# A change to a kernel

A Trainium2 kernel in Tile. Each change is traced through the code before it is run; then its result is given, and at the end why.

## The inputs

From the reference program:

~~~python
D_MODEL = 1024
BATCH = 1
SEQ = 512
DEPTH = 2
N_A_LAYERS = DEPTH // 2
N_B_LAYERS = DEPTH - N_A_LAYERS
HG_EXPAND = 128
HG_HEADS = D_MODEL // HG_EXPAND
HG_DV = D_MODEL // HG_HEADS
HG_CHUNK = 32
ATT_HEAD_DIM = 64
ATT_Q_HEADS = D_MODEL // ATT_HEAD_DIM
ATT_KV_HEADS = 2
ATT_GROUP = ATT_Q_HEADS // ATT_KV_HEADS
WINDOW = 128
D_FF = 2816
CONV_WIDTH = 3
EPS = 1e-6
F32 = jnp.float32
GRID_W = 64
CTX_LEN = 256
N_MIXERS = 4
Q_BLOCK = 128
NORM_EPS = 1e-6
NEG_INF = -1e30
ROPE_BASE = 10000.0
ROPE_DIM = 64
MLA_HEADS = 8
MLA_Q_RANK = 384
MLA_KV_RANK = 256
MLA_NOPE = 128
MLA_ROPE = ROPE_DIM
MLA_V = 128
MLA_WIDTH = MLA_HEADS * MLA_V
HY_WIDTH = D_MODEL
HY_ORDER = 2
HY_SHORT = 3
HY_EMB = 33
HY_BANDS = (HY_EMB - 1) // 2
HY_FILT_HIDDEN = 64
HY_DECAY_TARGET = 1e-2
HY_FAST_DECAY = 0.3
HY_SLOW_DECAY = 1.5
SWA_Q_HEADS = 16
SWA_KV_HEADS = 4
SWA_GROUP = SWA_Q_HEADS // SWA_KV_HEADS
SWA_HEAD_DIM = ROPE_DIM
SWA_WINDOW = 128
SWA_WIDTH = SWA_Q_HEADS * SWA_HEAD_DIM
def setup_inputs(seed=0):
    out = dict(first_inputs(seed))
    for name, value in second_inputs(seed + 1).items():
        if name != "x":
            out[name + "_2"] = value
    return out
def setup_inputs(seed=0):
    import zlib
    import numpy as np
    out = dict(_drawn_inputs(seed))
    spreads = {}
    factors = {'hg_norm': 2.819,
     'hg_lb_logits': 6.912,
     'hg_out_norm': 4.362,
     'kv_norm': 8.0,
     'attn_norm': 8.0,
     'attn_sinks': 2.993,
     'ffn_norm': 3.039,
     'ffn_conv_b': 4.276,
     'final_norm': 2.858,
     'ctx_2': 7.584,
     'c_ctx_2': 3.128,
     'norm_g_2': 8.0,
     'ada_b_2': 7.149,
     'final_g_2': 2.801,
     'mla_q_norm_g_2': 8.0,
     'mla_kv_norm_g_2': 8.0,
     'mla_w_uq_2': 3.449,
     'hy_conv_b_2': 8.0,
     'hy_filt_freq_2': 8.0}
    for name, (base, spread) in spreads.items():
        noise = np.random.default_rng([zlib.crc32(name.encode()), seed]).standard_normal(out[name].shape)
        drawn = base * np.exp(spread * noise) if base else spread * noise
        out[name] = __import__('jax').numpy.asarray(drawn.astype(out[name].dtype))
    for name, factor in factors.items():
        out[name] = (out[name] * factor).astype(out[name].dtype)
    return out
~~~

## The kernel

This version passes the check below. Parts that the changes do not touch are left out, as marked.

~~~python
import math
from contextlib import ExitStack, contextmanager
import numpy as np
import concourse.bacc as bacc
import concourse.bass as bass
import concourse.tile as tile
from concourse import mybir
from concourse.bass_utils import run_bass_kernel_spmd
F32 = mybir.dt.float32
F32R = mybir.dt.float32r
I32 = mybir.dt.int32
U8 = mybir.dt.uint8
AF = mybir.ActivationFunctionType
ALU = mybir.AluOpType
AX = mybir.AxisListType
PSUM = bass.MemoryType.PSUM
P = 128
T = 512
D = 1024
KD = D // P
NT = T // P
EPS = 1e-6
DFF = 2816
NFF = DFF // P
HFF = NFF // 2
WU = 1024
class Vecs:
    def __init__(self):
        self.cols = []
        self.at = {}
        self.n = 0
    def add(self, name, v):
        v = np.asarray(v).reshape(-1)
        k = v.size // P
        self.at[name] = (self.n, k)
        self.cols.append(v.reshape(k, P).T)
        self.n += k
def w_feat(w):
    k, n = w.shape
    return np.ascontiguousarray(w.reshape(k // P, P, n // P, P).transpose(2, 1, 0, 3)).reshape(n // P, P, k)
def w_tok(w, cols, kper):
    k, n = w.shape
    a = w.reshape(k // P // kper, kper, P, n // cols, cols).transpose(3, 0, 2, 1, 4)
    return np.ascontiguousarray(a).reshape(n // cols, k // P // kper, P, kper * cols)
def x_feat(x):
    t, d = x.shape
    return np.ascontiguousarray(x.T.reshape(d // P, P, t).transpose(1, 0, 2))
def layout(inp):
    a = {}
    g = {k: np.asarray(v) for k, v in inp.items()}
    vec = Vecs()
    a["xT"] = x_feat(g["x"][0])
    w = g["hg_w_in"][0]
    a["hg_q"] = w_feat(w[:, :D])
    a["hg_f"] = w_feat(w[:, D : 2 * D])
    a["hg_i"] = w_tok(w[:, 2 * D : 3 * D], 512, 2)
    a["hg_g"] = w_tok(w[:, 3 * D :], 512, 2)
    a["hg_o"] = w_feat(g["hg_w_out"][0])
    vec.add("hg_norm", g["hg_norm"])
    vec.add("lb0", g["hg_lb_logits"][0])
    vec.add("lb1", g["hg_lb_logits"][1])
    vec.add("hg_on", g["hg_out_norm"])
    for l in range(2):
        up = g["ffn_w_up"][l]
        a[f"up{l}"] = np.stack([w_feat(up[:, :DFF]), w_feat(up[:, DFF:])], 1)
        dn = g["ffn_w_down"][l]
        a[f"dn{l}"] = np.stack([w_feat(dn[: DFF // 2]), w_feat(dn[DFF // 2 :])])
        vec.add(f"ffn_norm{l}", g["ffn_norm"][l])
        for j in range(3):
            vec.add(f"cw{l}{j}", g["ffn_conv_w"][l, j])
        vec.add(f"cb{l}", g["ffn_conv_b"][l])
    perm = np.concatenate([np.r_[64 * j : 64 * j + 64, 512 + 64 * j : 576 + 64 * j] for j in range(8)])
    a["wk"] = w_feat(g["w_kv"][:, :P])
    a["wv"] = w_feat(g["w_kv"][:, P:])
    a["wq"] = w_feat(g["attn_w_q"][0][:, perm])
    a["wo"] = w_feat(g["attn_w_o"][0][perm, :])
    vec.add("kv_norm", g["kv_norm"])
    vec.add("attn_norm", g["attn_norm"])
    a["sinks"] = np.ascontiguousarray(np.broadcast_to(g["attn_sinks"], (P, 16)))
    qi = np.arange(P)[:, None] + P
    dist = qi - np.arange(2 * P)[None, :]
    slopes = 2.0 ** (-8.0 * np.arange(1, 17) / 16)
    bias = np.where((dist >= 0) & (dist < 128), -8.0 * slopes[:, None, None] * dist, -1e30)
    a["alibi"] = np.ascontiguousarray(bias.transpose(1, 0, 2).astype(np.float32))
    aw = g["ada_w_2"].reshape(2, KD, P, 3, D)
    a["ada"] = np.ascontiguousarray(aw.transpose(0, 3, 1, 2, 4))
# ... lines 87 to 105 left out
    ukn = w_feat(uk[:, :, :P].reshape(256, 1024))
    ukv = w_tok(uk[:, :, P:].reshape(256, 1024), 256, 2)[:, 0]
    a["m_q"] = np.concatenate([uqn[0::2], uqn[1::2]], 2)
    a["m_k"] = np.concatenate([uqr, ukn[0::2], ukn[1::2]], 2)
# ... lines 110 to 112 left out
    inv = 10000.0 ** (-np.arange(n, dtype=np.float64) / n)
    tt = np.arange(T)
    ang = np.concatenate([(tt // 64)[:, None] * inv, (tt % 64)[:, None] * inv], 1)
    pi_ = np.arange(P)
    sgn = np.where(pi_ % 64 < 32, -1.0, 1.0)
# ... lines 118 to 131 left out
    feat = np.concatenate([tpos, np.cos(bands * wpos), -np.sin(bands * wpos)], 1)
    order = np.r_[0:T:2, 1:T:2]
    a["hf_x"] = np.ascontiguousarray(feat[order].T.astype(np.float32))
    a["hf_w0"] = g["hy_filt_w_in_2"][0]
    wh = g["hy_filt_w_hid_2"][0]
    a["hf_w1"] = wh[0]
    a["hf_w2"] = np.concatenate([wh[1], wh[1]], 1)
    fb = np.concatenate([g["hy_filt_b_2"][0], g["hy_filt_freq_2"][0]], 0).T
    a["hf_bf"] = np.concatenate([fb, fb], 0)
# ... lines 141 to 154 left out
    for b in (1, 2, 4, 8, 16, 32, 64):
        ms.append((s // (2 * b) == t // (2 * b)) & (s % (2 * b) < b) & (t % (2 * b) >= b))
    a["masks"] = np.ascontiguousarray(np.stack(ms, 1).astype(np.uint8)).view(np.int32)
    a["ident"] = np.eye(P, dtype=np.float32)
    return a, vec.at
def build(nc, tc, a, vat, out, ctx, stop=None):
    def pool(name, space=None):
        if space is None:
            return ctx.enter_context(tc.tile_pool(name=name, bufs=1))
        return ctx.enter_context(tc.tile_pool(name=name, bufs=1, space=space))
    cp = pool("const")
    sp = pool("sb")
    dp = ctx.enter_context(tc.tile_pool(name="dram", bufs=1, space=bass.MemoryType.DRAM))
    phase = [None, None, None]
    cnt = [0]
    BUFS = dict(xh=8, xl=8, raw=3, whi=3, wlo=3)
    def sb(tag, n=512, dt=F32, bufs=None):
        cnt[0] += 1
        if tag in ("t", "sq", "sqt", "rb"):
            b = phase[2][tag]
            if isinstance(b, tuple):
                tag, b = b
            return phase[0].tile([P, n], dt, name=f"{tag}_{cnt[0]}", tag=tag, bufs=b)
        return sp.tile([P, n], dt, name=f"{tag}_{cnt[0]}", tag=tag, bufs=bufs or BUFS[tag])
    def pt(tag, n=512, dt=F32, bufs=1):
        cnt[0] += 1
        return phase[0].tile([P, n], dt, name=f"{tag}_{cnt[0]}", tag=tag, bufs=bufs)
    def ppair(bufs):
        return pt("ph", 512, F32R, bufs), pt("pl", 512, F32R, bufs)
    @contextmanager
    def in_phase(name, **banks):
        with tc.tile_pool(name=name, bufs=1, reuse_waits="tile") as p_:
            with tc.tile_pool(name=name + "_ps", bufs=1, space=PSUM, reuse_waits="tile") as q_:
                phase[:] = p_, q_, dict(dict(t=6, sq=2, sqt=2, rb=1), **banks)
                yield
    fill = [None]
    @contextmanager
    def filler(name):
        with tc.tile_pool(name=name, bufs=1, reuse_waits="tile") as p_:
            fill[0] = p_
            yield
    def fl(tag, n=512, dt=F32, bufs=1):
        cnt[0] += 1
        return fill[0].tile([P, n], dt, name=f"{tag}_{cnt[0]}", tag=tag, bufs=bufs)
    def small(n=4):
        cnt[0] += 1
        return sp.tile([P, n], F32, name=f"sm_{cnt[0]}", tag=f"sm{n}", bufs=24)
    def ps(tag="acc", n=512):
        cnt[0] += 1
        return phase[1].tile([P, n], F32, name=f"{tag}_{cnt[0]}", tag=tag, bufs=phase[2][tag])
    def const(name, shape, dt=F32):
        t = cp.tile(shape, dt, name=name)
        nc.sync.dma_start(t, a[name])
        return t
    vec = const("vec", list(a["vec"].shape))
    def vcol(name, k=0):
        o, n = vat[name]
        return vec[:, o + k : o + k + 1]
    def vall(name):
        o, n = vat[name]
        return vec[:, o : o + n]
    h = []
    for k in range(KD):
        t_ = cp.tile([P, T], F32, name=f"h{k}")
        nc.scalar.dma_start(t_, a["xT"][:, k, :])
        h.append(t_)
    ones = cp.tile([P, P], F32, name="ones")
    nc.gpsimd.memset(ones, 1.0)
    def wload(src, n):
        raw = sb("raw", WU)
        nc.sync.dma_start(raw[:, :n], src)
        hi = sb("whi", WU, F32R)
        nc.scalar.copy(hi[:, :n], raw[:, :n])
        lo = sb("wlo", WU, F32R)
        nc.vector.tensor_sub(lo[:, :n], raw[:, :n], hi[:, :n].bitcast(F32))
        return hi, lo
    def mm3(dst, wh, wl, xh, xl, first, last):
        nc.tensor.matmul(dst, wh, xh, start=first, stop=False)
        nc.tensor.matmul(dst, wh, xl, start=False, stop=False)
        nc.tensor.matmul(dst, wl, xh, start=False, stop=last)
    def proj_feat(src, xs):
        ks = len(xs)
        acc = ps()
        parts = -(-ks * P // WU)
        per = -(-ks // parts)
        for k0 in range(0, ks, per):
            k1 = min(ks, k0 + per)
            wh, wl = wload(src[:, k0 * P : k1 * P], (k1 - k0) * P)
            for k in range(k0, k1):
                c = slice((k - k0) * P, (k - k0 + 1) * P)
                mm3(acc, wh[:, c], wl[:, c], xs[k][0], xs[k][1], k == 0, k == ks - 1)
        return acc
    def proj_tok(src, half):
        accs = [ps() for _ in range(NT)]
        for kk in range(KD // 2):
            wh, wl = wload(src[half, kk], 1024)
            for j in range(2):
                k = 2 * kk + j
                c = slice(j * 512, (j + 1) * 512)
                for t_ in range(NT):
                    s = slice(t_ * P, (t_ + 1) * P)
                    xh, xl = xs[k]
                    nc.tensor.matmul(accs[t_], xh[:, s], wh[:, c], start=k == 0, stop=False)
                    nc.tensor.matmul(accs[t_], xl[:, s], wh[:, c], start=False, stop=False)
                    nc.tensor.matmul(accs[t_], xh[:, s], wl[:, c], start=False, stop=k == KD - 1)
        return accs
    def split(src, scale=None, dst=None):
        hi, lo = dst or (sb("xh", 512, F32R), sb("xl", 512, F32R))
        if scale is None:
            nc.scalar.copy(hi, src)
            nc.vector.tensor_sub(lo, src, hi.bitcast(F32))
        else:
            nc.scalar.activation(hi, src, AF.Copy, scale=scale)
            nc.vector.scalar_tensor_tensor(lo, src, scale, hi.bitcast(F32), ALU.mult, ALU.subtract)
        return hi, lo
    def rsqrt(dst, x, n):
        y = small(n)
        nc.vector.tensor_scalar(y.bitcast(I32), x.bitcast(I32), 1, None, ALU.logical_shift_right)
        nc.vector.tensor_scalar(y.bitcast(I32), y.bitcast(I32), -1, 0x5F3759DF, ALU.mult, ALU.add)
        for i in range(3):
            u = small(n)
            nc.vector.scalar_tensor_tensor(u, y, -0.5, x, ALU.mult, ALU.mult)
            nc.vector.tensor_mul(u, u, y)
            o = dst if i == 2 else small(n)
            nc.vector.scalar_tensor_tensor(o, u, 1.5, y, ALU.add, ALU.mult)
            y = o
    def sumsq(tiles, scales=None, n=T, tag="sq"):
        acc = sb(tag)[:, :n]
        for k, t_ in enumerate(tiles):
            q = sb("sqt")[:, :n] if k else acc
            nc.scalar.activation(q, t_, AF.Square, scale=1.0 if scales is None else scales[k])
            if k:
                nc.vector.tensor_add(acc, acc, q)
        return acc
    def tok_sums(acc, nt=NT):
        s = ps("aux0")
        for c in range(nt):
            nc.tensor.matmul(s[:, c : c + 1], acc[:, c * P : (c + 1) * P], ones[:, 0:1], start=True, stop=True)
        return s
    def bcast(rt, nt=NT):
        b = ps("aux0")
        for c in range(nt):
            dg = sb("dg", P, bufs=4)
            nc.vector.tensor_scalar(dg, ident, rt[:, c : c + 1], None, ALU.mult)
            nc.tensor.matmul(b[:, c * P : (c + 1) * P], ones, dg, start=True, stop=True)
        r = sb("rb")
        nc.vector.tensor_copy(r[:, : nt * P], b[:, : nt * P])
        return r
    def transpose4(dst, srcs):
        for c, src in enumerate(srcs):
            nc.tensor.transpose(dst[:, c * P : (c + 1) * P], src, ident)
    def rms_rt(acc, n=D, nt=NT):
        s = tok_sums(acc, nt)
        v = small(nt)
        nc.vector.tensor_scalar(v, s[:, :nt], 1.0 / n, EPS, ALU.mult, ALU.add)
        rt = small(nt)
        rsqrt(rt, v, nt)
        return rt
    def rms_stats(tiles, n=D):
        rt = rms_rt(sumsq(tiles), n)
        return rt, bcast(rt)
    def add_h(n, acc):
        nc.vector.tensor_add(h[n], h[n], acc)
    def finish():
        for k in range(KD):
            nc.sync.dma_start(out[:, k, :], h[k])
    with in_phase("hgrn", acc=4, aux0=2, aux1=2):
        xs = [split(h[k], vcol("hg_norm", k)) for k in range(KD)]
        v0 = proj_tok(a["hg_i"], 0)
        ident = const("ident", [P, P])
        masks = const("masks", [P, 8, P // 4], I32).bitcast(U8)
        rt, rb = rms_stats(h)
        rts = small()
        nc.vector.tensor_scalar(rts, rt, 128.0**-0.5, None, ALU.mult)
        lb = cp.tile([P, 4, KD], F32, name="lb")
        l0, oml = lb[:, 0], lb[:, 1]
        e0, e1 = lb[:, 2], lb[:, 3]
        nc.vector.tensor_tensor(e0, vall("lb0"), vall("lb1"), ALU.subtract)
        nc.scalar.activation(l0, e0, AF.Sigmoid)
        nc.scalar.activation(oml, e0, AF.Sigmoid, scale=-1.0)
        v = [[None] * 2 for _ in range(NT)]
        for half in range(2):
            accs = proj_tok(a["hg_i"], half) if half else v0
            for t_ in range(NT):
                v[t_][half] = pt("ph", bufs=11)
                nc.vector.tensor_scalar(v[t_][half], accs[t_], rts[:, t_ : t_ + 1], None, ALU.mult)
        fg = []
        for n in range(KD):
            acc = proj_feat(a["hg_f"][n], xs)
            u = sb("t")
            nc.vector.tensor_mul(u, acc, rb)
            s = sb("t")
            nc.scalar.activation(s, u, AF.Sigmoid)
            f = pt("hT", bufs=8)
            nc.vector.tensor_scalar(f, s, oml[:, n : n + 1], l0[:, n : n + 1], ALU.mult, ALU.add)
            fg.append(f)
        sg = [[None] * 2 for _ in range(NT)]
        for half in range(2):
            accs = proj_tok(a["hg_g"], half)
            for t_ in range(NT):
                sg[t_][half] = pt("pl", bufs=11)
                nc.scalar.activation(sg[t_][half], accs[t_], AF.Silu, scale=rt[:, t_ : t_ + 1])
        SD = [pt(f"SD{i}").rearrange("p (c t) -> p c t", c=NT) for i in range(3)]
        for t_ in SD:
            nc.gpsimd.memset(t_, 0.0)
        zs = []
        for n in range(KD):
            acc = proj_feat(a["hg_q"][n], xs)
            u = sb("t")
            nc.vector.tensor_mul(u, acc, rb)
            Q = pt("hQ", bufs=3)
            nc.scalar.activation(Q, u, AF.Silu)
            Tt = fg[n]
            K = pt("hK", bufs=3)
            nc.vector.tensor_scalar(K, Tt, -1.0, 1.0, ALU.mult, ALU.add)
            S = SD[n % 3]
            So = pt("hS", 512, bufs=3)
            S1 = pt("hS1", 256, bufs=3)
            def diag(m):
                sc = ps(f"aux{n % 2}")
                for c in range(NT):
                    cs = slice(c * P, (c + 1) * P)
                    nc.tensor.matmul(sc[:, cs], K[:, cs], Q[:, cs], start=True, stop=True)
                nc.vector.copy_predicated(S, masks[:, m : m + 1, :].broadcast_to([P, NT, P]), sc.rearrange("p (c t) -> p c t", c=NT))
            diag(0)
            nc.vector.tensor_mul(Q, Q, Tt)
            b = 1
            m = 1
            while b < T:
                if b <= 64:
                    diag(m)
                    m += 1
                elif b == 128:
                    sc = ps(f"aux{n % 2}")
                    for j in range(2):
                        ks = slice(2 * j * P, (2 * j + 1) * P)
                        qs = slice((2 * j + 1) * P, (2 * j + 2) * P)
                        nc.tensor.matmul(sc[:, j * P : (j + 1) * P], K[:, ks], Q[:, qs], start=True, stop=True)
                    nc.scalar.copy(S1, sc[:, :256])
                else:
                    sc = ps(f"aux{n % 2}")
                    for j in range(2):
                        nc.tensor.matmul(sc[:, j * 256 : (j + 1) * 256], K[:, j * P : (j + 1) * P], Q[:, 256:], start=True, stop=True)
                    nc.scalar.copy(So, sc)
                nb = T // b
                if nb > 2:
                    tv = Tt.rearrange("p (n two b) -> p n two b", two=2, b=b)
                    qv = Q.rearrange("p (n two b) -> p n two b", two=2, b=b)
                    kv = K.rearrange("p (n two b) -> p n two b", two=2, b=b)
                    nc.vector.tensor_mul(qv[:, :, 1, :], qv[:, :, 1, :], tv[:, :, 0, 0:1].broadcast_to([P, nb // 2, b]))
                    nc.vector.tensor_mul(kv[:, :, 0, :], kv[:, :, 0, :], tv[:, :, 1, 0:1].broadcast_to([P, nb // 2, b]))
                    nc.vector.tensor_mul(tv[:, :, 0, 0], tv[:, :, 0, 0], tv[:, :, 1, 0])
                b *= 2
            o = ps(f"aux{n % 2}")
            half, cc = n // 4, slice((n % 4) * P, (n % 4 + 1) * P)
            for tt in range(NT):
                for sc_ in range(tt + 1):
                    if sc_ == tt:
                        blk = S[:, tt, :]
                    elif tt - sc_ == 1 and tt % 2 == 1:
                        blk = S1[:, (sc_ // 2) * P : (sc_ // 2 + 1) * P]
                    else:
                        o0 = sc_ * 256 + (tt - 2) * P
                        blk = So[:, o0 : o0 + P]
                    nc.tensor.matmul(o[:, tt * P : (tt + 1) * P], blk, v[sc_][half][:, cc], start=sc_ == 0, stop=sc_ == tt)
            ss = small()
            junk = pt(f"z{n % 2}", bufs=1)
            for tt in range(NT):
                nc.scalar.activation(junk[:, tt * P : (tt + 1) * P], o[:, tt * P : (tt + 1) * P], AF.Square, accum_out=ss[:, tt : tt + 1])
            vv = small()
            nc.vector.tensor_scalar(vv, ss, 1.0 / P, EPS, ALU.mult, ALU.add)
            ro = small()
            rsqrt(ro, vv, NT)
            z = pt(f"z{n % 2}", bufs=1)
            zt = ps(f"aux{n % 2}")
            for tt in range(NT):
                cs = slice(tt * P, (tt + 1) * P)
                nc.vector.scalar_tensor_tensor(z[:, cs], o[:, cs], ro[:, tt : tt + 1], sg[tt][half][:, cc], ALU.mult, ALU.mult)
                nc.tensor.transpose(zt[:, cs], z[:, cs], ident)
            zs.append(split(zt, vcol("hg_on"), ppair(11)))
        for n in range(KD):
            acc = proj_feat(a["hg_o"][n], zs)
            add_h(n, acc)
    if stop == "A":
        return finish()
    def ffn(l, filler=iter(())):
        rt, rb = rms_stats(h)
        xs = [split(h[k], vcol(f"ffn_norm{l}", k)) for k in range(KD)]
        for half in range(2):
            prods = []
            for j in range(HFF):
                n = half * HFF + j
                acc = proj_feat(a[f"up{l}"][n, 0], xs)
                g = sb("t")
                nc.vector.tensor_mul(g, acc, rb)
                c = sb("t")
                nc.scalar.activation(c, g, AF.Identity, bias=vcol(f"cb{l}", n), scale=vcol(f"cw{l}2", n))
                for d in (1, 2):
                    nc.vector.scalar_tensor_tensor(c[:, d:], g[:, : T - d], vcol(f"cw{l}{2 - d}", n), c[:, d:], ALU.mult, ALU.add)
                nc.scalar.activation(c, c, AF.Silu)
                nc.vector.tensor_mul(c, c, rb)
                acc = proj_feat(a[f"up{l}"][n, 1], xs)
                p = g
                nc.vector.tensor_mul(p, acc, c)
                prods.append(split(p, None, ppair(11)))
                next(filler, None)
                next(filler, None)
            for n in range(KD):
                acc = proj_feat(a[f"dn{l}"][half, n], prods)
                add_h(n, acc)
                next(filler, None)
        for _ in filler:
            pass
    def ada(l, third, vecs, res):
        accs = [fl("aacc", D, bufs=2) for _ in vecs]
        for k in range(KD):
            raw = fl("araw", D, bufs=2)
            nc.sync.dma_start(raw, a["ada"][l, third, k])
            for acc, v_ in zip(accs, vecs):
                if k == 0:
                    nc.vector.tensor_scalar(acc, raw, v_[:, k : k + 1], None, ALU.mult)
                else:
                    nc.vector.scalar_tensor_tensor(acc, raw, v_[:, k : k + 1], acc, ALU.mult, ALU.add)
            yield
        for acc in accs:
            sp_ = ps("aux0")
            for j in range(KD):
                nc.tensor.matmul(sp_[:, j : j + 1], acc[:, j * P : (j + 1) * P], ones[:, 0:1], start=True, stop=True)
            cnt[0] += 1
            o = cp.tile([P, KD], F32, name=f"ada_{cnt[0]}")
            nc.vector.tensor_add(o, sp_[:, :KD], vall(f"ada_b{l}")[:, third * KD : (third + 1) * KD])
            res.append(o)
    def gains(l, sc):
        cnt[0] += 1
        o = cp.tile([P, KD], F32, name=f"gain_{cnt[0]}")
        nc.vector.scalar_tensor_tensor(o, sc, 1.0, vall(f"norm_g{l}"), ALU.add, ALU.mult)
        return o
    def modulated(x, gain, rb, shift, n=T, dst=None):
        hi, lo = dst or (sb("xh", 512, F32R), sb("xl", 512, F32R))
        t_ = sb("t")[:, :n]
        nc.vector.scalar_tensor_tensor(t_, x, gain, rb[:, :n], ALU.mult, ALU.mult)
        nc.scalar.activation(hi[:, :n], t_, AF.Identity, bias=shift)
        nc.vector.scalar_tensor_tensor(lo[:, :n], t_, shift, hi[:, :n].bitcast(F32), ALU.add, ALU.subtract)
        return hi, lo
    mods = {}
    def ada_all():
        sv = [cp.tile([P, KD], F32, name=f"silu_c{i}") for i in range(2)]
        nc.scalar.activation(sv[0], vall("c"), AF.Silu)
        nc.scalar.activation(sv[1], vall("cc"), AF.Silu)
        for l in range(2):
            for third in range(3):
                mods[l, third] = []
                yield from ada(l, third, sv if l == 0 and third < 2 else sv[:1], mods[l, third])
    with in_phase("ffn0", acc=6, aux0=2), filler("ada"):
        ffn(0, ada_all())
    (shift, shift_c), (scale, scale_c), (gate_y,) = (mods[0, i] for i in range(3))
    (shift1,), (scale1,), (gate1,) = (mods[1, i] for i in range(3))
    if stop == "B":
        return finish()
    with in_phase("swa", acc=4, aux0=2, aux1=2):
        rt, rb = rms_stats(h)
        big = [pt(f"big{i}", KD * T, F32R).rearrange("p (j t) -> p j t", j=KD) for i in range(2)]
        xkv = [split(h[k], vcol("kv_norm", k), (big[0][:, k], big[1][:, k])) for k in range(KD)]
# ... lines 518 to 521 left out
        acc = proj_feat(a["wk"][0], xkv)
        kT = pt("kT")
        nc.vector.tensor_mul(kT, acc, rb)
        acc = proj_feat(a["wv"][0], xkv)
        vT = sb("t")
        nc.vector.tensor_mul(vT, acc, rb)
        vps = ps("aux1")
        transpose4(vps, [vT[:, c * P : (c + 1) * P] for c in range(NT)])
        vtok = pt("vtok")
        nc.scalar.copy(vtok, vps)
        xs = [split(h[k], vcol("attn_norm", k)) for k in range(KD)]
        oh, ol = [pt(f"big{i}", KD * T, F32R).rearrange("p (j t) -> p j t", j=KD) for i in range(2)]
        for G in range(2):
            qT = []
            for j in range(4 * G, 4 * G + 4):
                acc = proj_feat(a["wq"][j], xs)
                q = pt("qT", bufs=6)
                nc.vector.tensor_mul(q, acc, rb)
                qT.append(q)
            for c in range(NT):
                cq = slice(c * P, (c + 1) * P)
                ns = 1 if c == 0 else 2
                w = ns * P
                s0 = (c + 1) * P - w
                opv = ps("aux1")
                for kv in range(2):
                    r = slice(64 * kv, 64 * kv + 64)
                    m = small()
                    e = []
                    for pr in range(2):
                        sc = ps("aux0")
                        for i in range(2):
                            j = 2 * pr + i
                            hd = 8 * kv + 4 * G + j
                            sl = slice(i * 256, i * 256 + w)
                            nc.tensor.matmul(sc[:, sl], qT[j][r, cq], kT[r, s0 : s0 + w], start=True, stop=True)
                            et = pt("e", 256, bufs=8)
                            nc.vector.tensor_tensor_reduce(et[:, :w], sc[:, sl], alibi[:, hd, 256 - w :], 0.125, sinks[:, hd : hd + 1], ALU.add, ALU.max, m[:, j : j + 1])
                            e.append(et)
                    h0 = 8 * kv + 4 * G
                    nm = small()
                    nc.vector.tensor_scalar(nm, m, -1.0, None, ALU.mult)
# ... lines 564 to 568 left out
                    for j in range(4):
                        nc.scalar.activation(e[j][:, :w], e[j][:, :w], AF.Exp, bias=nm[:, j : j + 1], accum_out=den[:, j : j + 1])
                    rd = small()
                    nc.vector.tensor_add(den, den, es)
# ... lines 573 to 575 left out
                    for b in range(ns):
                        tp = ps("aux1")
                        transpose4(tp, [e[j][:, b * P : (b + 1) * P] for j in range(4)])
                        pT = pt("pT", bufs=4)
                        nc.scalar.copy(pT, tp)
                        st = s0 // P + b
                        nc.tensor.matmul(opv[r, :], vtok[:, st * P + 64 * kv : st * P + 64 * kv + 64], pT, start=b == 0, stop=b == ns - 1)
                o_h, o_l = oh[:, 4 * G : 4 * G + 4, cq], ol[:, 4 * G : 4 * G + 4, cq]
                ov = opv.rearrange("p (j t) -> p j t", j=4)
                nc.scalar.copy(o_h, ov)
                nc.vector.tensor_sub(o_l, ov, o_h.bitcast(F32))
        os_ = [(oh[:, j, :], ol[:, j, :]) for j in range(KD)]
# ... lines 588 to 592 left out
    spec = dp.tile([2, 4, 2, P, 1024], F32, name="spec")
    def dft_tables(which, get):
        res = []
        for i in which:
            raw = sb("raw", WU)
            nc.sync.dma_start(raw[:, :512], a["dft"][i])
            th, tl = get("th", 512, F32R, len(which)), get("tl", 512, F32R, len(which))
            split(raw[:, :512], None, (th, tl))
            res.append([x.rearrange("p (t f) -> p t f", t=2) for x in (th, tl)])
        return res
    def dft(o, tab, xh, xl):
        th, tl = tab
        for ft in range(2):
            fs = slice(ft * P, (ft + 1) * P)
            for t_ in range(2):
                mm3(o[:, ft * 256 : ft * 256 + 256], th[:, t_, fs], tl[:, t_, fs], xh[:, t_], xl[:, t_], t_ == 0, t_ == 1)
    def filters():
        tabs = dft_tables((0, 1, 2, 3), fl)
        x = fl("fko", 1024, bufs=2)[:, :512]
        nc.sync.dma_start(x[:33, :], a["hf_x"])
        ws = []
        for i in range(3):
            w_ = fl(f"hw{i}", P if i == 2 else 64)
            nc.sync.dma_start(w_[: 33 if i == 0 else 64, :], a[f"hf_w{i}"])
            ws.append(w_)
        bf = fl("hbf", 6)
        nc.sync.dma_start(bf, a["hf_bf"])
        fbs = fl("hfbs", 3)
        nc.vector.tensor_mul(fbs, bf[:, 3:6], bf[:, 0:3])
        MAGIC = 12582912.0
        C1 = 6.28125
        C2 = float(np.float32(2 * math.pi - C1))
        C3 = float(2 * math.pi - C1 - float(np.float32(2 * math.pi - C1)))
        yield
        for i in range(3):
            kk, m = (33 if i == 0 else 64), (P if i == 2 else 64)
            o = ps("aux0")
            nc.tensor.matmul(o[:m, :], ws[i][:kk, :m], x[:kk, :], start=True, stop=True)
            arg, n_ = fl("fh", 1024)[:, :512], fl("fo", 1024)[:, :512]
            ar, nr = arg[:m, :], n_[:m, :]
# ... lines 633 to 639 left out
            nc.scalar.activation(x[:m, :], ar, AF.Sin)
            yield
        hd, hh = fl("hd", 512, F32R), fl("fob", 512, F32R)
        nc.scalar.copy(hd[:64, :], x[:64, :])
        nc.scalar.copy(hh[64:, :], x[64:, :])
        nc.vector.tensor_sub(hd[64:, :], x[64:, :], hh[64:, :].bitcast(F32))
        for ch in range(4):
            dec = fl("dec", 1024)
            nc.sync.dma_start(dec, a["hf_dec"][ch])
            for o_ in range(2):
                wr = fl("hwo", 512)
                nc.sync.dma_start(wr, a["hf_wo"][o_, ch])
                for pm in range(2):
                    w_ = fl("hwc", 256)
                    nc.vector.tensor_tensor(w_, wr[:, :256], wr[:, 256:], ALU.subtract if pm else ALU.add)
                    w2h, w2l = fl("hwh", 256, F32R), fl("hwl", 256, F32R)
                    split(w_, None, (w2h, w2l))
                    fh, fo = fl("fh", 1024, F32R), fl("fo", 1024, F32R)
                    for hf in range(2):
                        o = ps("aux1")
                        for t_ in range(2):
                            ts_ = slice((2 * hf + t_) * P, (2 * hf + t_ + 1) * P)
                            os = o[:, t_ * 256 : t_ * 256 + 256]
                            nc.tensor.matmul(os, hd[:, ts_], w2h, start=True, stop=False)
                            nc.tensor.matmul(os, hd[:, ts_], w2l, start=False, stop=True)
                        hs = slice(hf * 512, hf * 512 + 512)
                        v_ = fl("fv", 512)
                        nc.vector.tensor_mul(v_, o, dec[:, hs])
                        split(v_, None, (fh[:, hs], fo[:, hs]))
                    f4, o4 = (x_.rearrange("p (e t c) -> p e t c", e=2, t=2) for x_ in (fh, fo))
                    pe_, po_ = ps("aux0"), ps("aux0")
                    dft(pe_, tabs[2 * pm], f4[:, 0], o4[:, 0])
                    dft(po_, tabs[2 * pm + 1], f4[:, 1], o4[:, 1])
                    ob = fl("fob", 512)
                    nc.scalar.copy(ob, po_)
                    ko = fl("fko", 1024, bufs=2)
                    nc.vector.tensor_add(ko[:, :512], pe_, ob)
                    if pm:
                        nc.vector.tensor_tensor(ko[:, 512:], ob, pe_, ALU.subtract)
                    else:
                        nc.vector.tensor_tensor(ko[:, 512:], pe_, ob, ALU.subtract)
                    nc.sync.dma_start(spec[o_, ch, pm], ko)
                    yield
    with in_phase("ffn1", acc=4, aux0=2, aux1=2, t=5), filler("filt"):
        ffn(1, filters())
    if stop == "D":
        return finish()
    with in_phase("mla", rb=2, acc=2, aux0=1, sc=2, tp=1):
        A = gains(0, scale)
        Ac = gains(0, scale_c)
        AF_ = cp.tile([P, KD], F32, name="AF_")
        nc.vector.tensor_mul(AF_, A, vall("final_norm"))
        NC = 256
        NK = T + NC
        ctx_ = []
        for k in range(0, KD, 2):
            t_ = sb("t")
            nc.sync.dma_start(t_.rearrange("p (k t) -> p k t", k=2), a["ctxT"][:, k : k + 2])
            ctx_ += [t_[:, :NC], t_[:, NC:]]
# ... lines 699 to 702 left out
        for k in range(KD):
            o0 = (k % 2) * NC
            dst = cb[k // 2][:, o0 : o0 + NC], cb[4 + k // 2][:, o0 : o0 + NC]
            xc.append(modulated(ctx_[k], Ac[:, k : k + 1], rbc, shift_c[:, k : k + 1], NC, dst))
        s1 = sumsq(h)
        s2 = sumsq(h, [vcol("final_norm", k) for k in range(KD)])
# ... lines 709 to 711 left out
        nc.vector.tensor_mul(m2, r1, r1)
        nc.vector.tensor_mul(m2, m2, sp2[:, :NT])
        nc.vector.tensor_scalar(m2, m2, 1.0 / D, EPS, ALU.mult, ALU.add)
        r2 = small()
# ... lines 716 to 719 left out
        xs = [modulated(h[k], AF_[:, k : k + 1], rb12, shift[:, k : k + 1]) for k in range(KD)]
# ... lines 721 to 723 left out
        nc.sync.dma_start(rope, a["rope"])
        def two(src):
            wh, wl = wload(src, D)
            oc, ox = ps(), ps()
            for o, xx, n in ((oc, xc, NC), (ox, xs, T)):
                for k in range(KD):
                    cs = slice(k * P, (k + 1) * P)
                    mm3(o[:, :n], wh[:, cs], wl[:, cs], xx[k][0][:, :n], xx[k][1][:, :n], k == 0, k == KD - 1)
            return oc, ox
        lat, sq = [], [None, None]
# ... lines 734 to 748 left out
        def swapped(o):
            x_ = sb("t")
            for qd in range(4):
                nc.scalar.copy(x_[32 * qd : 32 * qd + 32, :], o[32 * (qd ^ 1) : 32 * (qd ^ 1) + 32, :])
            return x_
        def roped(dst, o, ct, st):
            x_ = swapped(o)
            nc.vector.tensor_mul(dst, o, ct)
            nc.vector.tensor_mul(x_, x_, st)
            nc.vector.tensor_add(dst, dst, x_)
# ... lines 759 to 776 left out
        for n in range(KD):
# ... lines 778 to 781 left out
            if n == 1:
# ... lines 783 to 786 left out
                nc.vector.tensor_mul(sinq, rope[:, 1], rbq)
        def mmk(o, wh, wl, w0, xx, cols):
            for k in range(len(xx)):
                cs = slice(w0 + k * P, w0 + (k + 1) * P)
                mm3(o, wh[:, cs], wl[:, cs], xx[k][0][:, cols], xx[k][1][:, cols], k == 0, k == len(xx) - 1)
# ... lines 792 to 829 left out
        SCALE = 192.0**-0.5
        zs = []
# ... lines 832 to 836 left out
                o = ps("aux0")
                for c in range(NT):
                    cs = slice(c * P, (c + 1) * P)
                    sc = ps("sc", 1024)
# ... lines 841 to 874 left out
    with in_phase("hyena", acc=2, aux0=1, tr=1, f=3, inv=1, sq=("ob", 1), sqt=("pmv", 1), t=2):
        A1 = gains(1, scale1)
        rt, rb = rms_stats(h)
        xs = [modulated(h[k], A1[:, k : k + 1], rb, shift1[:, k : k + 1]) for k in range(KD)]
        tabs = dft_tables((0, 1, 2, 3, 4, 5), pt)
        inv_tabs = [tabs[4], tabs[5], tabs[1], tabs[3]]
        def conv_proj(n):
            acc = proj_feat(a["hy_in"][n], xs)
            c = pt("x", bufs=6)
            nc.scalar.activation(c, acc, AF.Identity, bias=vcol("hb", n), scale=vcol("hw1", n))
            nc.vector.scalar_tensor_tensor(c[:, 1:], acc[:, : T - 1], vcol("hw0", n), c[:, 1:], ALU.mult, ALU.add)
            nc.vector.scalar_tensor_tensor(c[:, : T - 1], acc[:, 1:], vcol("hw2", n), c[:, : T - 1], ALU.mult, ALU.add)
            return c
        def long_conv(o_, ch, z):
# ... lines 889 to 899 left out
            Z = []
# ... lines 901 to 972 left out
        rt, rb = rms_stats(h)
# ... lines 974 to 976 left out
def trace(nc, a, vat, out, stop=None):
    with tile.TileContext(nc) as tc:
        with ExitStack() as ctx:
            build(nc, tc, a, vat, out, ctx, stop)
def kernel(**inputs):
    arrays, vat = layout(inputs)
    nc = bacc.Bacc("TRN2", target_bir_lowering=False, num_devices=1)
    aps = {}
    for name, v in arrays.items():
        aps[name] = nc.dram_tensor(f"in_{name}", v.shape, mybir.dt.from_np(v.dtype), kind="ExternalInput").ap()
    out = nc.dram_tensor("out_y", (P, KD, T), F32, kind="ExternalOutput").ap()
    trace(nc, aps, vat, out)
    r = run_bass_kernel_spmd(nc, [{f"in_{n}": v for n, v in arrays.items()}], core_ids=[0])
    y = np.asarray(r.results[0]["out_y"])
    return np.ascontiguousarray(y.transpose(2, 1, 0)).reshape(1, T, D)
~~~

## The check

Each version is built for the chip and then run in the instruction-level simulator with its race detector on. The run must end, and the outputs must be finite and agree with the reference within bounds. A version can fail by a data race, a semaphore race, a deadlock, NaN or inf, wrong values, a read of memory that it has not written, or a refusal by the build. The simulator fills memory that was never written with NaN and refuses most reads of bytes that still belong to an earlier tile. Tile gives a tile its slot at its first write; tiles of one tag take their slots in the order in which the code first writes them, while other ready work may be reordered; a deadlock over slots is found when the kernel is built. The race detector takes semaphore waits and drains, with what follows from them, as order. Queue order serves between TensorE's matmuls and transposes, except in the row-tile case below; on another engine it does not order a compute instruction's write after an earlier compute instruction's read, whatever the distance. It also counts as data races, when nothing orders them, two engines on one PSUM bank and 32-partition quadrant, reads included; two matmuls from different row tiles of one tiling mode into one bank and quadrant; and two Pool instructions in which different Q7 cores both read or both write the same 16 partitions, the cores being counted from each operand's start partition. A wait on an engine's compute instruction covers its earlier compute instructions. Most reads of SBUF or PSUM bytes last written under another tensor's name are refused, padding included.

## Change 1, to the kernel above

~~~diff
--- before.py
+++ after.py
@@ -53,8 +53,10 @@
     w = g["hg_w_in"][0]
     a["hg_q"] = w_feat(w[:, :D])
     a["hg_f"] = w_feat(w[:, D : 2 * D])
-    a["hg_i"] = w_tok(w[:, 2 * D : 3 * D], 512, 2)
-    a["hg_g"] = w_tok(w[:, 3 * D :], 512, 2)
+    a["hg_i0"] = w_tok(w[:, 2 * D : 2 * D + 512], 512, 2)
+    a["hg_g0"] = w_tok(w[:, 3 * D : 3 * D + 512], 512, 2)
+    a["hg_i1"] = w_tok(w[:, 2 * D + 512 : 3 * D], 256, 4)
+    a["hg_g1"] = w_tok(w[:, 3 * D + 512 :], 256, 4)
     a["hg_o"] = w_feat(g["hg_w_out"][0])
     vec.add("hg_norm", g["hg_norm"])
     vec.add("lb0", g["hg_lb_logits"][0])
@@ -244,10 +246,24 @@
                 c = slice((k - k0) * P, (k - k0 + 1) * P)
                 mm3(acc, wh[:, c], wl[:, c], xs[k][0], xs[k][1], k == 0, k == ks - 1)
         return acc
-    def proj_tok(src, half):
-        accs = [ps() for _ in range(NT)]
+    def proj_tok_q(src, xs):
+        for qt in range(2):
+            ws = [wload(src[qt, i], 1024) for i in range(2)]
+            for t_ in range(NT):
+                s = slice(t_ * P, (t_ + 1) * P)
+                acc = ps()
+                for k in range(KD):
+                    wh, wl = ws[k // 4]
+                    c = slice((k % 4) * 256, (k % 4 + 1) * 256)
+                    xh, xl = xs[k]
+                    nc.tensor.matmul(acc[:, :256], xh[:, s], wh[:, c], start=k == 0, stop=False)
+                    nc.tensor.matmul(acc[:, :256], xl[:, s], wh[:, c], start=False, stop=False)
+                    nc.tensor.matmul(acc[:, :256], xh[:, s], wl[:, c], start=False, stop=k == KD - 1)
+                yield qt, t_, acc[:, :256]
+    def proj_tok(src, xs, tags):
+        accs = [ps(tg) for tg in tags]
         for kk in range(KD // 2):
-            wh, wl = wload(src[half, kk], 1024)
+            wh, wl = wload(src[0, kk], 1024)
             for j in range(2):
                 k = 2 * kk + j
                 c = slice(j * 512, (j + 1) * 512)
@@ -318,9 +334,11 @@
     def finish():
         for k in range(KD):
             nc.sync.dma_start(out[:, k, :], h[k])
-    with in_phase("hgrn", acc=4, aux0=2, aux1=2):
+    with in_phase("hgrn", acc=2, aux0=2, aux1=2, aux2=2, sq=1):
         xs = [split(h[k], vcol("hg_norm", k)) for k in range(KD)]
-        v0 = proj_tok(a["hg_i"], 0)
+        TOKA = ("aux0", "aux0", "aux1", "aux1")
+        TOKB = ("aux2", "aux2", "acc", "acc")
+        v0 = proj_tok(a["hg_i0"], xs, TOKA)
         ident = const("ident", [P, P])
         masks = const("masks", [P, 8, P // 4], I32).bitcast(U8)
         rt, rb = rms_stats(h)
@@ -333,66 +351,83 @@
         nc.scalar.activation(l0, e0, AF.Sigmoid)
         nc.scalar.activation(oml, e0, AF.Sigmoid, scale=-1.0)
         v = [[None] * 2 for _ in range(NT)]
-        for half in range(2):
-            accs = proj_tok(a["hg_i"], half) if half else v0
+        def values(accs):
             for t_ in range(NT):
-                v[t_][half] = pt("ph", bufs=11)
-                nc.vector.tensor_scalar(v[t_][half], accs[t_], rts[:, t_ : t_ + 1], None, ALU.mult)
+                v[t_][0] = pt("ph", bufs=11)
+                nc.scalar.activation(v[t_][0], accs[t_], AF.Copy, scale=rts[:, t_ : t_ + 1])
+        sg = [[None] * 2 for _ in range(NT)]
+        def gates(accs):
+            for t_ in range(NT):
+                sg[t_][0] = pt("pl", bufs=11)
+                nc.scalar.activation(sg[t_][0], accs[t_], AF.Silu, scale=rt[:, t_ : t_ + 1])
+        def second_half(dst, src, tag, func, r_):
+            for qt, t_, acc in proj_tok_q(src, xs):
+                if qt == 0:
+                    dst[t_][1] = pt(tag, bufs=11)
+                nc.scalar.activation(dst[t_][1][:, qt * 256 : qt * 256 + 256], acc, func, scale=r_[:, t_ : t_ + 1])
+        values(v0)
         fg = []
         for n in range(KD):
             acc = proj_feat(a["hg_f"][n], xs)
             u = sb("t")
             nc.vector.tensor_mul(u, acc, rb)
-            s = sb("t")
-            nc.scalar.activation(s, u, AF.Sigmoid)
+            nc.scalar.activation(u, u, AF.Sigmoid)
             f = pt("hT", bufs=8)
-            nc.vector.tensor_scalar(f, s, oml[:, n : n + 1], l0[:, n : n + 1], ALU.mult, ALU.add)
+            nc.vector.tensor_scalar(f, u, oml[:, n : n + 1], l0[:, n : n + 1], ALU.mult, ALU.add)
             fg.append(f)
-        sg = [[None] * 2 for _ in range(NT)]
-        for half in range(2):
-            accs = proj_tok(a["hg_g"], half)
-            for t_ in range(NT):
-                sg[t_][half] = pt("pl", bufs=11)
-                nc.scalar.activation(sg[t_][half], accs[t_], AF.Silu, scale=rt[:, t_ : t_ + 1])
-        SD = [pt(f"SD{i}").rearrange("p (c t) -> p c t", c=NT) for i in range(3)]
-        for t_ in SD:
-            nc.gpsimd.memset(t_, 0.0)
-        zs = []
-        for n in range(KD):
+        gates(proj_tok(a["hg_g0"], xs, TOKB))
+        def queries(n):
             acc = proj_feat(a["hg_q"][n], xs)
             u = sb("t")
             nc.vector.tensor_mul(u, acc, rb)
             Q = pt("hQ", bufs=3)
             nc.scalar.activation(Q, u, AF.Silu)
+            return Q
+        SD = [pt(f"SD{i}").rearrange("p (c t) -> p c t", c=NT) for i in range(3)]
+        for t_ in SD:
+            nc.gpsimd.memset(t_, 0.0)
+        zs = []
+        Qs = {0: queries(0), 1: queries(1)}
+        for n in range(KD):
+            if n + 2 < KD:
+                Qs[n + 2] = queries(n + 2)
+            aux = f"aux{n % 3}"
+            Q = Qs.pop(n)
             Tt = fg[n]
             K = pt("hK", bufs=3)
-            nc.vector.tensor_scalar(K, Tt, -1.0, 1.0, ALU.mult, ALU.add)
+            nc.scalar.activation(K, Tt, AF.Identity, bias=ones[:, 0:1], scale=-1.0)
             S = SD[n % 3]
             So = pt("hS", 512, bufs=3)
             S1 = pt("hS1", 256, bufs=3)
-            def diag(m):
-                sc = ps(f"aux{n % 2}")
+            def diag():
+                sc = ps(aux)
                 for c in range(NT):
                     cs = slice(c * P, (c + 1) * P)
                     nc.tensor.matmul(sc[:, cs], K[:, cs], Q[:, cs], start=True, stop=True)
-                nc.vector.copy_predicated(S, masks[:, m : m + 1, :].broadcast_to([P, NT, P]), sc.rearrange("p (c t) -> p c t", c=NT))
-            diag(0)
+                return sc.rearrange("p (c t) -> p c t", c=NT)
+            def masked(m):
+                nc.vector.copy_predicated(S, masks[:, m : m + 1, :].broadcast_to([P, NT, P]), diag())
+            masked(0)
             nc.vector.tensor_mul(Q, Q, Tt)
             b = 1
             m = 1
             while b < T:
-                if b <= 64:
-                    diag(m)
+                if b <= 16:
+                    masked(m)
                     m += 1
+                elif b <= 64:
+                    sc = diag()
+                    for r0 in range(0, P, 2 * b):
+                        nc.scalar.copy(S[r0 : r0 + b, :, r0 + b : r0 + 2 * b], sc[r0 : r0 + b, :, r0 + b : r0 + 2 * b])
                 elif b == 128:
-                    sc = ps(f"aux{n % 2}")
+                    sc = ps(aux)
                     for j in range(2):
                         ks = slice(2 * j * P, (2 * j + 1) * P)
                         qs = slice((2 * j + 1) * P, (2 * j + 2) * P)
                         nc.tensor.matmul(sc[:, j * P : (j + 1) * P], K[:, ks], Q[:, qs], start=True, stop=True)
                     nc.scalar.copy(S1, sc[:, :256])
                 else:
-                    sc = ps(f"aux{n % 2}")
+                    sc = ps(aux)
                     for j in range(2):
                         nc.tensor.matmul(sc[:, j * 256 : (j + 1) * 256], K[:, j * P : (j + 1) * P], Q[:, 256:], start=True, stop=True)
                     nc.scalar.copy(So, sc)
@@ -401,11 +436,15 @@
                     tv = Tt.rearrange("p (n two b) -> p n two b", two=2, b=b)
                     qv = Q.rearrange("p (n two b) -> p n two b", two=2, b=b)
                     kv = K.rearrange("p (n two b) -> p n two b", two=2, b=b)
-                    nc.vector.tensor_mul(qv[:, :, 1, :], qv[:, :, 1, :], tv[:, :, 0, 0:1].broadcast_to([P, nb // 2, b]))
-                    nc.vector.tensor_mul(kv[:, :, 0, :], kv[:, :, 0, :], tv[:, :, 1, 0:1].broadcast_to([P, nb // 2, b]))
-                    nc.vector.tensor_mul(tv[:, :, 0, 0], tv[:, :, 0, 0], tv[:, :, 1, 0])
+                    if b == 128:
+                        nc.vector.tensor_scalar(qv[:, 1, 1, :], qv[:, 1, 1, :], tv[:, 1, 0, 0:1], None, ALU.mult)
+                        nc.vector.tensor_scalar(kv[:, 0, 0, :], kv[:, 0, 0, :], tv[:, 0, 1, 0:1], None, ALU.mult)
+                    else:
+                        nc.vector.tensor_mul(qv[:, :, 1, :], qv[:, :, 1, :], tv[:, :, 0, 0:1].broadcast_to([P, nb // 2, b]))
+                        nc.vector.tensor_mul(kv[:, :, 0, :], kv[:, :, 0, :], tv[:, :, 1, 0:1].broadcast_to([P, nb // 2, b]))
+                        nc.vector.tensor_mul(tv[:, :, 0, 0], tv[:, :, 0, 0], tv[:, :, 1, 0])
                 b *= 2
-            o = ps(f"aux{n % 2}")
+            o = ps(aux)
             half, cc = n // 4, slice((n % 4) * P, (n % 4 + 1) * P)
             for tt in range(NT):
                 for sc_ in range(tt + 1):
@@ -418,20 +457,24 @@
                         blk = So[:, o0 : o0 + P]
                     nc.tensor.matmul(o[:, tt * P : (tt + 1) * P], blk, v[sc_][half][:, cc], start=sc_ == 0, stop=sc_ == tt)
             ss = small()
-            junk = pt(f"z{n % 2}", bufs=1)
+            z = pt(f"z{n % 3}")
             for tt in range(NT):
-                nc.scalar.activation(junk[:, tt * P : (tt + 1) * P], o[:, tt * P : (tt + 1) * P], AF.Square, accum_out=ss[:, tt : tt + 1])
+                nc.scalar.activation(z[:, tt * P : (tt + 1) * P], o[:, tt * P : (tt + 1) * P], AF.Square, accum_out=ss[:, tt : tt + 1])
             vv = small()
             nc.vector.tensor_scalar(vv, ss, 1.0 / P, EPS, ALU.mult, ALU.add)
             ro = small()
             rsqrt(ro, vv, NT)
-            z = pt(f"z{n % 2}", bufs=1)
-            zt = ps(f"aux{n % 2}")
+            z = pt(f"z{n % 3}")
+            zt = ps(aux)
             for tt in range(NT):
                 cs = slice(tt * P, (tt + 1) * P)
                 nc.vector.scalar_tensor_tensor(z[:, cs], o[:, cs], ro[:, tt : tt + 1], sg[tt][half][:, cc], ALU.mult, ALU.mult)
                 nc.tensor.transpose(zt[:, cs], z[:, cs], ident)
             zs.append(split(zt, vcol("hg_on"), ppair(11)))
+            if n == 1:
+                second_half(v, a["hg_i1"], "ph", AF.Copy, rts)
+            if n == 2:
+                second_half(sg, a["hg_g1"], "pl", AF.Silu, rt)
         for n in range(KD):
             acc = proj_feat(a["hg_o"][n], zs)
             add_h(n, acc)
~~~

### Trace

Step 1, the hunks in order.
- `layout`: `hg_i`/`hg_g` become `hg_i0`/`hg_g0` (first 512 columns, kper 2) and `hg_i1`/`hg_g1` (last 512 columns, 256 at a time, kper 4).
- `proj_tok_q` is new: two `wload` pairs held per quarter, one `acc` bank per token tile, [P, 256] outputs.
- `proj_tok` takes `xs` and a list of PSUM tags.
- The "hgrn" phase: `acc` 4→2, new `aux2=2`, `sq` 2→1. `v0` goes into TOKA, which is aux0 twice and aux1 twice.
- `values`, `gates` and `second_half` replace the loops; evacuation moves to ScalarE. The sigmoid runs in place in `u`.
- `queries` runs two heads ahead. The head's PSUM tag is `aux{n % 3}`.
- `K` is made on ScalarE. The b = 32 and 64 blocks are copied by ScalarE by partition range. The b = 128 scalings are restricted.
- Tags `z0..z2` replace `z0, z1`. Second halves are computed after n = 1 and n = 2.

Step 2, the arrays. For `hg_i0`, k = 1024 and n = 512: the reshape is (4, 2, 128, 1, 512), giving a result of (1, 4, 128, 1024). `src[0, kk]` with kk 0..3 fits. For `hg_i1` the reshape is (2, 4, 128, 2, 256), giving (2, 2, 128, 1024). `src[qt, i]` fits, and slice `(k % 4) * 256` inside `ws[k // 4]` picks k-tile k: k = 0 is ws[0] column 0, k = 5 is ws[1] column 256, k = 7 is ws[1] column 768. The indices are right.

Step 3, PSUM size. 2 + 2 + 2 + 2 = 8 tiles of 512 fp32, one 2 KiB bank each. The Trainium skill's PSUM page gives 8 banks per partition, so the pool fits exactly. In SBUF, `z2` adds 2 KiB and `sq=1` removes 2 KiB, so the net is zero.

Step 4, the first use of the new tags. The code runs `v0 = proj_tok(a["hg_i0"], xs, TOKA)`. With `accs = [ps(tg) for tg in tags]`, accs[0] and accs[1] carry tag aux0, accs[2] and accs[3] tag aux1. Their first writes are the k = 0 matmuls for t_ = 0..3. `bufs=phase[2]["aux0"]` is 2, so accs[0] and accs[1] take both aux0 slots.

What frees them? Their only readers are in `values(v0)`: `nc.scalar.activation(v[t_][0], accs[t_], AF.Copy, scale=rts[:, t_ : t_ + 1])`. That needs `rts`, written by `nc.vector.tensor_scalar(rts, rt, ...)`, and `rt` comes from `rt, rb = rms_stats(h)`, which the code places between `proj_tok` and `values`.

Step 5, inside `rms_stats`. `rms_rt(sumsq(tiles), n)` calls `tok_sums`, whose first line is `s = ps("aux0")`. This is the third aux0 tile in order of first write. Its matmuls write `s[:, c : c + 1]`, and `nc.vector.tensor_scalar(v, s[:, :nt], ...)` followed by `rsqrt` make `rt`. So:
- the first write of `s` needs an aux0 slot, hence the release of accs[0] or accs[1];
- that release follows the `values` read of accs[0] or accs[1];
- that read needs `rts`, hence `rt`, hence `s`.

This is a closed cycle.

Step 6, can anything break it? Could `s` be written before accs[0]? Tiles of one tag are first written in code order, and the `v0` matmuls precede `rms_stats` in the code, so no. Could accs[1] be written later than `s`? The same rule forbids it. Is there another reader or an earlier release? `v0` is passed only to `values`. Does the tag carry more slots? The phase line says `aux0=2`, and the default dict has no aux0 entry. The old code put these four tiles in `acc=4`, which left both aux0 slots free for `tok_sums` and `bcast`; the new tags remove that separation. `bcast` would ask for a fourth aux0 tile behind the same wait.

Step 7, the remaining places, briefly. `gates(proj_tok(a["hg_g0"], xs, TOKB))` holds both `acc` and both `aux2` slots, but its readers need only `rt`, made long before, so that group closes by itself.

`ph` slots: v first half 4, zs[0], zs[1], v second half 4, zs[2] make 11. zs[3] then takes the slot of v[0][0], whose last reader is the `o` matmul of n = 3, issued before that split. `pl`: 4 + 3 + 4 = 11, and zs[3] takes the slot of sg[0][0], last read by n = 3's `z`. Both work.

`hQ` with 3 slots: queries(0), (1) and (2) fill them. At n = 1 queries(3) reuses Q0, whose last read is in head 0. This is sound.

Step 8, the mask replacement. For b = 32, r0 = 0 and 64: rows 0..31 with columns 32..63, and rows 64..95 with columns 96..127. For b = 64, rows 0..63 with columns 64..127. These equal the mask `s % (2b) < b`, `t % (2b) >= b` within one 2b block. Start partitions 0 and 64 are quadrant starts, and the destination is SBUF. `m` stops after index 5, which is b = 16. The values agree.

Step 9, b = 128 with nb = 4. The later b = 256 matmuls read only K blocks 0 and 1 and Q blocks 2 and 3. K block 0 is scaled by the total of block 1 (`kv[:, 0, 0]`), and Q block 3 by the total of block 2 (`qv[:, 1, 1]`). The dropped products and the dropped `tv` update have no later reader, since b = 256 gives nb = 2. `K` as Identity(-1·T + 1), with its bias from `ones`, written by the Pool memset, is the same formula and a legal [P, 1] operand.

Step 10, weighing. The arithmetic, layout and space all hold on the printed lines. The aux0 cycle of steps 4 to 6 holds on every schedule and stands at the start of the first phase: the normalisation statistics wait for a bank that only their own result can free. A deadlock over slots is found when the kernel is built, so nothing later is reached. The forecast is a deadlock reported at build.

Verdict before the run: it deadlocks (chance of passing: 3 in 100).

### Result

The version deadlocked.

~~~text
DeadlockException: Deadlock detected!
Tile aux0_41_272 (needed by I-273, InstMatmult from kernel.py::308) is waiting for a slot of tag 'aux0' of pool 'hgrn_ps' (bufs=2); all of that tag's slots are held by aux0_17_121, aux0_18_122.
Tile acc_73_398 (needed by I-405, InstMatmult from kernel.py::234) is waiting for a slot of tag 'acc' of pool 'hgrn_ps' (bufs=2); all of that tag's slots are held by acc_61_326, acc_67_362.
Tile whi_93_509 (needed by I-510, InstTensorCopy from kernel.py::229) is waiting for a slot of tag 'whi' of pool 'sb' (bufs=3); all of that tag's slots are held by whi_75_401, whi_81_437, whi_87_473.
Tile raw_113_618 (needed by I-619, InstDMACopy from kernel.py::227) is waiting for a slot of tag 'raw' of pool 'sb' (bufs=3); all of that tag's slots are held by raw_104_579, raw_92_507, raw_98_543.
If the tiles on a line above must be live at the same time, raise bufs= for their tag or give some of them another tag.
  line 1031, in kernel: trace(nc, aps, vat, out)
  line 1021, in trace: with tile.TileContext(nc) as tc:
~~~

## Trying a fix

Steps 4 to 6 of the trace found this fault: `aux0_41_272` is the `s` of `tok_sums`, and the holders `aux0_17_121` and `aux0_18_122` are `accs[0]` and `accs[1]` of `v0`. The waits for `acc`, `whi` and `raw` follow behind it.

~~~diff
--- before.py
+++ after.py
@@ -337,5 +337,5 @@
     with in_phase("hgrn", acc=2, aux0=2, aux1=2, aux2=2, sq=1):
         xs = [split(h[k], vcol("hg_norm", k)) for k in range(KD)]
-        TOKA = ("aux0", "aux0", "aux1", "aux1")
+        TOKA = ("aux1", "aux1", "aux2", "aux2")
         TOKB = ("aux2", "aux2", "acc", "acc")
         v0 = proj_tok(a["hg_i0"], xs, TOKA)
~~~

`v0` now fills `aux1` and `aux2`, so both `aux0` slots are free for `s` and the tile of `bcast`. `TOKB` asks for `aux2` again, but those slots are released by `values`, whose scale no longer depends on them. The PSUM count stays at 8 banks. What remains is a fault that the deadlock hid, in the head pipeline, the partition-range copies or the late second halves; their slot counts and indices recount correctly. Chance of passing: 88 in 100.

The patched version passed the check.

The run confirms that the slot cycle is gone and that no second fault stood behind it in the check; the patched version was not run on a chip. The patch cures the fault. It gives up the separate banks of `v0` and `hg_g0`: the first two `TOKB` accumulators now wait for `values` to release `aux2`. Moving `ident` and `rms_stats(h)` ahead of `v0` would also break the cycle, but no run tested that.

## Why change 1 failed

The deciding rule is the check's own: Tile gives a tile its slot at its first write, and tiles of one tag are first written in code order. Once earlier tiles hold every slot of a tag, the next tile of that tag must therefore not be something that the readers of all those holders need. Before the change `v0` lay in `acc=4`, and that kept both `aux0` slots free for `tok_sums` and `bcast`.

On a chip. The build stops while the instructions are being ordered, so no program exists and nothing reaches a chip.

The trace in hindsight. The forecast was right, and by the real cause. Steps 4 to 6 decided it, and they hold. Recounted: 2 + 2 + 2 + 2 = 8 banks; 11 `ph` tiles and 11 `pl` tiles up to the point where zs[3] reuses a slot; mask index 5 at b = 16. The patched version keeps the other hunks and passes, which supports steps 7 to 9 together, though no run tested one of those hunks alone. The deciding steps rested on no left-out line.

To carry over. When accumulators move to another PSUM tag, list every later request for that tag that comes before their readers, helpers such as `tok_sums` and `bcast` included. Where the tag has no slot left for such a request, check whether the readers that would free one depend on it.
